# A change to a kernel

A Trainium2 kernel in Tile. Each change is traced through the code before it is run; then its result is given, and at the end why.

## The inputs

From the reference program:

~~~python
D_MODEL = 1024
BATCH = 1
SEQ = 1024
DEPTH = 2
DEC_BATCH = 8
DEC_SEQ = 16
PAST_LEN = 256
CHUNK = 64
Q_BLOCK = 128
D_POOL = D_MODEL // 2
POOL_WINDOWS = (2, 4, 8, 16)
N_POOL_GROUPS = 4
POOL_GROUP = D_POOL // N_POOL_GROUPS
POOL_HIST = max(POOL_WINDOWS) - 1
N_HEADS = 8
HEAD_DIM = 64
QK_DIM = 2 * HEAD_DIM
V_DIM = 2 * HEAD_DIM
Q_WIDTH = N_HEADS * QK_DIM
D_ATT = N_HEADS * V_DIM
ROPE_THETA = 10000.0
LN_EPS = 1e-5
RMS_EPS = 1e-5
ALPHA = (2 * DEPTH) ** 0.25
BETA = (8 * DEPTH) ** -0.25
IN_WIDTHS = (D_POOL, D_POOL, Q_WIDTH, Q_WIDTH, D_ATT, D_ATT, D_MODEL, D_MODEL)
IN_SPLITS = tuple(int(s) for s in np.cumsum(IN_WIDTHS)[:-1])
D_IN = sum(IN_WIDTHS)
kernel_name = "pool_diffattn_deepnorm_stream_step"
_drawn_inputs = setup_inputs
def setup_inputs(seed: int = 0) -> dict:
    key = jax.random.key(seed)
    ks = jax.random.split(key, 20)
    f32 = jnp.float32
    nrm = lambda k, shp: jax.random.normal(k, shp, f32)
    return {
        'x_prompt': nrm(ks[0], (BATCH, SEQ, D_MODEL)),
        'x_sample': nrm(ks[1], (DEC_BATCH, DEC_SEQ, D_MODEL)),
        'cache_k': nrm(ks[2], (DEPTH, DEC_BATCH, PAST_LEN, N_HEADS, QK_DIM)),
        'cache_v': nrm(ks[3], (DEPTH, DEC_BATCH, PAST_LEN, N_HEADS, V_DIM)),
        'state_pool': nrm(ks[4], (DEPTH, DEC_BATCH, POOL_HIST, D_POOL)),
        'ln_in_g': 1.0 + 0.02 * nrm(ks[5], (D_MODEL,)),
        'ln_in_b': 0.02 * nrm(ks[6], (D_MODEL,)),
        'w_in': nrm(ks[7], (DEPTH, D_MODEL, D_IN)) * D_MODEL ** -0.5,
        'w_pool': nrm(ks[8], (DEPTH, N_POOL_GROUPS, POOL_GROUP, POOL_GROUP)) * POOL_GROUP ** -0.5,
        'pool_scale': 1.0 + 0.02 * nrm(ks[9], (DEPTH, D_POOL)),
        'lambda_qk': 0.1 * nrm(ks[10], (DEPTH, 4, HEAD_DIM)),
        'subln_w': 1.0 + 0.02 * nrm(ks[11], (DEPTH, V_DIM)),
        'w_a': nrm(ks[12], (DEPTH, D_POOL, D_MODEL)) * (D_POOL ** -0.5) * BETA,
        'w_b': nrm(ks[13], (DEPTH, D_ATT, D_MODEL)) * (D_ATT ** -0.5) * BETA,
        'w_o': nrm(ks[14], (DEPTH, D_MODEL, D_MODEL)) * (D_MODEL ** -0.5) * BETA,
        'ln_g': 1.0 + 0.02 * nrm(ks[15], (DEPTH, D_MODEL)),
        'ln_b': 0.02 * nrm(ks[16], (DEPTH, D_MODEL)),
    }
def setup_inputs(seed=0):
    import zlib
    import numpy as np
    out = dict(_drawn_inputs(seed))
    spreads = {}
    factors = {'state_pool': 4.568,
     'ln_in_g': 2.679,
     'pool_scale': 23.392,
     'lambda_qk': 8.0,
     'subln_w': 54.395,
     'ln_in_b': 3.227}
    for name, (base, spread) in spreads.items():
        noise = np.random.default_rng([zlib.crc32(name.encode()), seed]).standard_normal(out[name].shape)
        drawn = base * np.exp(spread * noise) if base else spread * noise
        out[name] = __import__('jax').numpy.asarray(drawn.astype(out[name].dtype))
    for name, factor in factors.items():
        out[name] = (out[name] * factor).astype(out[name].dtype)
    return out
~~~

## The kernel

This version passes the check below. Parts that the changes do not touch are left out, as marked.

~~~python
import math
from contextlib import ExitStack
import numpy as np
import concourse.bass as bass
import concourse.tile as tile
from concourse import mybir
from concourse.masks import make_identity
from concourse._compat import with_exitstack
F32 = mybir.dt.float32
F32R = mybir.dt.float32r
AF = mybir.ActivationFunctionType
ALU = mybir.AluOpType
AX = mybir.AxisListType
P = 128
D = 1024
SEQ = 1024
DEPTH = 2
DB = 8
DS = 16
PAST = 256
T = SEQ + DB * DS
NT = T // P
NG = 3
GW = T // NG
H = 8
KD = D // P
HIST = 15
WINDOWS = (2, 4, 8, 16)
LN_EPS = 1e-5
RMS_EPS = 1e-5
ALPHA = (2 * DEPTH) ** 0.25
NEG = -1.0e30
U_PX, U_PG, U_Q, U_K, U_GA, U_GB, U_AG = 0, 4, 8, 16, 24, 32, 40
NU = 48
NB = 6
NW = 3
NS = 2
@with_exitstack
def trunk(ctx, tc, a):
    nc = tc.nc
    V, S, G, PE = nc.vector, nc.scalar, nc.gpsimd, nc.tensor
    dma = nc.sync.dma_start
    const = ctx.enter_context(tc.tile_pool(name="const", bufs=1))
    small = ctx.enter_context(tc.tile_pool(name="small", bufs=3))
    xp = ctx.enter_context(tc.tile_pool(name="xp", bufs=1))
    wp = ctx.enter_context(tc.tile_pool(name="wp", bufs=1))
    dram = ctx.enter_context(tc.tile_pool(name="dram", bufs=1, space=bass.MemoryType.DRAM))
    psum = ctx.enter_context(tc.tile_pool(name="psum", bufs=1, space=bass.MemoryType.PSUM))
    def dr(name, shape):
        return dram.tile(shape, F32, tag=name, name=name)
    def bank(tag):
        return psum.tile([P, 512], F32, tag=tag, name="ps_" + tag, bufs=2)
    turn = [0]
    def ps_any():
        turn[0] += 1
        return bank(("lin", "tr")[turn[0] % 2])
    def ps_two():
        return psum.tile([P, 2, 512], F32, tag="two", name="ps_two", bufs=2)
    pending = []
    def later(n, fn):
        pending.append([n, fn])
    def tick():
        due = []
        for e in pending:
            e[0] -= 1
            if e[0] <= 0:
                due.append(e)
        for e in due:
            pending.remove(e)
            e[1]()
    def flush():
        while pending:
            pending.pop(0)[1]()
    ident = const.tile([P, P], F32, name="ident")
    make_identity(nc, ident)
    mhalf = const.tile([P, 16], F32, name="mhalf")
    G.memset(mhalf, -0.5)
    cmask = const.tile([P, 2, P], F32, name="cmask")
    bdm = const.tile([P, 2], F32, name="bdm")
    sab = const.tile([P, 2], F32, name="sab")
    cfix = const.tile([P, 4, 16], F32, name="cfix")
    azt = const.tile([P, 2, 4, 64], F32, name="azt")
    G.memset(azt, 0.0)
    plan = []
    for l in range(DEPTH):
        for i in range(16):
            plan.append((a["wt"][l, U_Q + 2 * (i // 4) + (i % 2) + (U_K - U_Q if i % 4 >= 2 else 0)], KD, P))
        for u in range(2):
            for i in range(4):
                plan.append((a["wv"][l, u, i], 2, 512))
        for g in range(4):
            plan.append((a["wt"][l, U_PX + g], KD, P))
            plan.append((a["wt"][l, U_PG + g], KD, P))
        for d in range(KD):
            plan.append((a["wt"][l, U_GA + d], KD, P))
            plan.append((a["wa"][l, d], 4, P))
        for d in range(KD):
            plan.append((a["wt"][l, U_AG + d], KD, P))
        for d in range(KD):
            plan.append((a["wt"][l, U_GB + d], KD, P))
        for d in range(KD):
            plan.append((a["wb"][l, d], KD, P))
        for u in range(2):
            for i in range(4):
                plan.append((a["wo"][l, u, i], 2, 512))
    class Weights:
        def __init__(self):
            self.staged = {}
            self.ready = {}
            self.nload = 0
            self.nsplit = 0
            self.nfree = 0
            self.nget = 0
            self.lo_engine = V
            self.live = []
            self.limit = NB
        def load(self, upto):
            while self.nload < min(upto, len(plan), self.nsplit + NS):
                src, k, n = plan[self.nload]
                st = wp.tile([P, 1024], F32, tag="ws", name="ws", bufs=NS)
                dma(st[:, :k * n], src)
                self.staged[self.nload] = st
                self.nload += 1
        def fill(self):
            while self.nsplit < min(len(plan), self.nfree + self.limit):
                i = self.nsplit
                self.load(i + 1)
                _, k, n = plan[i]
                c = k * n
                st = self.staged.pop(i)
                if self.live.count(0) < NW:
                    self.live.append(0)
                    hi = wp.tile([P, 1024], F32R, tag="wh", name="wh", bufs=NW)
                    lo = wp.tile([P, 1024], F32R, tag="wl", name="wl", bufs=NW)
                else:
                    self.live.append(1)
                    hi = wp.tile([P, 1024], F32R, tag="fa", name="fa", bufs=NB - NW)
                    lo = wp.tile([P, 1024], F32R, tag="fb", name="fb", bufs=NB - NW)
                S.copy(hi[:, :c], st[:, :c])
                self.lo_engine.tensor_tensor(out=lo[:, :c], in0=st[:, :c], in1=hi[:, :c].bitcast(F32),
                                             op=ALU.subtract)
                self.ready[i] = (hi[:, :c].rearrange("p (k n) -> p k n", k=k),
                                 lo[:, :c].rearrange("p (k n) -> p k n", k=k))
                self.nsplit += 1
                later(1, lambda: self.load(len(plan)))
        def get(self):
            i = self.nget
            self.nget += 1
            return i, self.ready.pop(i)
        def free(self, n=1):
            self.nfree += n
            del self.live[:n]
            self.fill()
    W = Weights()
    def tmm_steps(ps, w, xh, xl, nk=KD):
        wh, wl = w
        for k in range(nk):
            yield lambda k=k: (
                PE.matmul(ps, wh[:, k, :], xh[:, k, :], start=(k == 0), stop=False),
                PE.matmul(ps, wh[:, k, :], xl[:, k, :], start=False, stop=False),
                PE.matmul(ps, wl[:, k, :], xh[:, k, :], start=False, stop=(k == nk - 1)))
    def tmm(*args, **kw):
        for f in tmm_steps(*args, **kw):
            f()
    def nmm(ps, pieces, lh, ll, kp=2):
        n = len(pieces)
        for i, (wh, wl) in enumerate(pieces):
            for j in range(kp):
                k = kp * i + j
                PE.matmul(ps, lh(k), wh[:, j, :], start=(k == 0), stop=False)
                PE.matmul(ps, lh(k), wl[:, j, :], start=False, stop=False)
                PE.matmul(ps, ll(k), wh[:, j, :], start=False, stop=(k == n * kp - 1))
    def x_slot(g, which):
        return xp.tile([P, KD, GW], F32R, tag=f"x{g}{which}", name=f"x{g}{which}")
    def to_T(xn, t, xT):
        g, o = divmod(t, 3)
        if xT[0][g] is None:
            xT[0][g] = x_slot(g, "h")
            xT[1][g] = x_slot(g, "l")
        ps = ps_two()
        for b in range(2):
            for j in range(4):
                k = 4 * b + j
                PE.transpose(ps[:, b, j * P:(j + 1) * P], xn[:, k * P:(k + 1) * P], ident)
            hi = xT[0][g][:, 4 * b:4 * b + 4, o * P:(o + 1) * P]
            lo = xT[1][g][:, 4 * b:4 * b + 4, o * P:(o + 1) * P]
            src = ps[:, b, :].rearrange("p (j t) -> p j t", j=4)
            S.copy(hi, src)
            V.tensor_tensor(out=lo, in0=src, in1=hi.bitcast(F32), op=ALU.subtract)
    def ln_scale(stats):
        mv = small.tile([P, 2], F32, tag="mv", name="mv")
        V.bn_aggr(out=mv, in_=stats)
        ve = small.tile([P, 1], F32, tag="ve", name="ve")
        V.tensor_scalar(out=ve, in0=mv[:, 1:2], scalar1=LN_EPS, scalar2=None, op0=ALU.add)
        rs = small.tile([P, 1], F32, tag="rs", name="rs")
        G.tensor_tensor(out=rs, in0=ve, in1=mhalf[:, 0:1], op=ALU.pow)
        return mv, rs
    def ln_norm(halves, mv, rs, pool, bufs):
        nm = small.tile([P, 1], F32, tag="nm", name="nm")
        V.scalar_tensor_tensor(out=nm, in0=mv[:, 0:1], scalar=-1.0, in1=rs, op0=ALU.mult, op1=ALU.mult)
        xn = pool.tile([P, D], F32, tag="xn", name="xn", bufs=bufs)
        for b in range(2):
            S.activation(out=xn[:, b * 512:(b + 1) * 512], in_=halves[b], func=AF.Identity, bias=nm, scale=rs)
        return xn
    def ln_affine(xn, gt, bt, eng):
        for b in range(2):
            c = slice(b * 512, (b + 1) * 512)
            eng[b].tensor_tensor(out=xn[:, c], in0=xn[:, c], in1=gt[:, c], op=ALU.mult)
            G.tensor_tensor(out=xn[:, c], in0=xn[:, c], in1=bt[:, c], op=ALU.add)
    def bcast(pool, src, tag):
        t = pool.tile([P, D], F32, tag=tag, name=tag)
        dma(t, src.to_broadcast([P, D]))
        return t
    x_d = [dr("x_d0", [T, D]), dr("x_d1", [T, D])]
    ctx.enter_context(tc.manual_schedule())
    def open_a1a(l):
        c = ctx.enter_context(ExitStack())
        return c, c.enter_context(tc.tile_pool(name=f"a1a_{l}", bufs=1, reuse_waits="tile"))
    opened = open_a1a(0)
    xT = ([None] * NG, [None] * NG)
    entry = ctx.enter_context(ExitStack())
    ep = entry.enter_context(tc.tile_pool(name="entry", bufs=1, side="right", reuse_waits="tile"))
    e_x, e_mv, e_xn = {}, {}, {}
    def e_load(t):
        if t < NT:
            e_x[t] = ep.tile([P, D], F32, tag="x", name="x", bufs=3)
            dma(e_x[t], a["x_prompt"][t * P:(t + 1) * P, :] if t < SEQ // P else a["x_sample"])
    for t in range(3):
        e_load(t)
    gt = bcast(ep, a["ln_in_g"], "gt")
    bt = bcast(ep, a["ln_in_b"], "bt")
    W.load(NS)
    dma(cmask, a["cmask"])
    dma(bdm, a["bdm"])
    dma(sab, a["sab"])
    dma(cfix, a["cfix"])
    def e_stats(t):
        x = e_x[t]
        st = small.tile([P, 2, 6], F32, tag="st", name="st")
        for b in range(2):
            V.bn_stats(out=st[:, b, :], in_=x[:, b * 512:(b + 1) * 512])
        e_mv[t] = ln_scale(st)
    def e_norm(t):
        x = e_x[t]
        e_xn[t] = ln_norm([x[:, :512], x[:, 512:]], *e_mv.pop(t), ep, 3)
        e_load(t + 3)
    def e_affine(t):
        ln_affine(e_xn[t], gt, bt, (V, V))
    def entry_steps():
        for n in range(NT + 3):
            if n < NT:
                e_stats(n)
            if 0 <= n - 1 < NT:
                e_norm(n - 1)
            if 0 <= n - 2 < NT:
                e_affine(n - 2)
            if n >= 3:
                dma(x_d[0][(n - 3) * P:(n - 2) * P, :], e_xn[n - 3])
                to_T(e_xn[n - 3], n - 3, xT)
                yield n - 3
    estep = entry_steps()
    def entry_upto(t):
        for r in estep:
            if r >= t:
                break
    tail = None
    for l in range(DEPTH):
        lam_init = 0.8 - 0.6 * math.exp(-0.3 * l)
        q_d = dr(f"q_d{l}", [2, 512, T])
        mt_d = dr(f"mt_d{l}", [KD, P, 2, T])
        g_d = dr(f"g_d{l}", [H, P, T])
        y_d = dr(f"y_d{l}", [H, P, T])
        kT = a["o_k"][l]
        v_o = a["o_v"][l]
        xh, xl = xT
        ap_ctx, ap = opened or open_a1a(l)
        opened = None
        cos = ap.tile([P, T], F32, name="cos")
        sin = ap.tile([P, T], F32, name="sin")
        def rope_chunk(hp, kind, w1, w2, g):
            sc = (0.125, 1.0)[kind]
            c0 = g * GW
            ps = ps_two()
            p1, p2 = ps[:, 0, :GW], ps[:, 1, :GW]
            tmm(p1, w1, xh[g], xl[g])
            tmm(p2, w2, xh[g], xl[g])
            cg, sg = cos[:, c0:c0 + GW], sin[:, c0:c0 + GW]
            tt = [ap.tile([P, GW], F32, tag=f"rt{j}", name=f"rt{j}", bufs=2) for j in range(4)]
            def evac():
                for j, (pp, cc) in enumerate(((p1, cg), (p1, sg), (p2, cg), (p2, sg))):
                    V.scalar_tensor_tensor(out=tt[j], in0=pp, scalar=sc, in1=cc, op0=ALU.mult, op1=ALU.mult)
                G.tensor_tensor(out=tt[0], in0=tt[0], in1=tt[3], op=ALU.subtract)
                G.tensor_tensor(out=tt[2], in0=tt[2], in1=tt[1], op=ALU.add)
                dst = q_d if kind == 0 else kT
                def store():
                    dma(dst[0, hp * P:(hp + 1) * P, c0:c0 + GW], tt[0])
                    dma(dst[1, hp * P:(hp + 1) * P, c0:c0 + GW], tt[2])
                later(1, store)
            return evac
        def rope_pair():
            return W.get()[1], W.get()[1]
        if l == 0:
            W.fill()
        pq, pk = rope_pair(), rope_pair()
        first = True
        for g, what in ((0, "qk"), (1, "qk"), (2, "qk")):
            if l == 0:
                entry_upto(3 * g + 2)
            if first:
                dma(cos, a["cos"])
                dma(sin, a["sin"])
                first = False
            for kind, pr in ((0, pq), (1, pk)):
                ev = rope_chunk(0, kind, *pr, g)
                if g == 2:
                    W.free(2)
                ev()
                tick()
        flush()
        if l == 0:
            entry.close()
        else:
            tail.close()
        for hp in range(1, H // 2):
            for kind in range(2):
                pr = rope_pair()
                for g in range(NG):
                    ev = rope_chunk(hp, kind, *pr, g)
                    if g == 2:
                        W.free(2)
                    ev()
                    tick()
        for u in range(2):
            pieces = [W.get()[1] for _ in range(4)]
            for t in range(NT):
                g, o = divmod(t, 3)
                ps = ps_any()
                nmm(ps, pieces, lambda k: xh[g][:, k, o * P:(o + 1) * P],
                    lambda k: xl[g][:, k, o * P:(o + 1) * P])
                if t == NT - 1:
                    W.free(4)
                vs = ap.tile([P, 512], F32, tag="vs", name="vs", bufs=2)
                S.copy(vs, ps)
                later(1, lambda t=t, u=u, vs=vs: dma(v_o[t * P:(t + 1) * P, u * 512:(u + 1) * 512], vs))
                tick()
        flush()
        ap_ctx.close()
        ap_ctx = ctx.enter_context(ExitStack())
        ap = ap_ctx.enter_context(tc.tile_pool(name=f"a1b_{l}", bufs=1, reuse_waits="tile"))
        lq = ap.tile([P, 4, 64], F32, tag="lq", name="lq")
        dma(lq.rearrange("p a b -> p (a b)"), a["lam"][l].to_broadcast([P, 256]))
        subc = small.tile([P, 1], F32, tag="subc", name="subc", bufs=2)
        dma(subc, a["subln"][l])
        psc = small.tile([P, 4], F32, tag="psc", name="psc", bufs=2)
        dma(psc, a["pscale"][l])
        yah = ap.tile([P, 4, T], F32R, name="yah")
        yal = ap.tile([P, 4, T], F32R, name="yal")
        nlam = small.tile([P, 1], F32, tag="nlam", name="nlam", bufs=2)
        sgn = small.tile([P, 1], F32, tag="sgn", name="sgn", bufs=2)
        def scalars():
            lpr = ap.tile([P, 2, 64], F32, tag="lpr", name="lpr")
            lqv = lq.rearrange("p (u v) b -> p u v b", v=2)
            V.tensor_tensor(out=lpr, in0=lqv[:, :, 0, :], in1=lqv[:, :, 1, :], op=ALU.mult)
            ls = small.tile([P, 2], F32, tag="ls", name="ls", bufs=1)
            V.tensor_reduce(out=ls, in_=lpr, axis=AX.X, op=ALU.add)
            le = small.tile([P, 2], F32, tag="le", name="le", bufs=1)
            S.activation(out=le, in_=ls, func=AF.Exp)
            lam = small.tile([P, 1], F32, tag="lamv", name="lamv", bufs=1)
            V.tensor_tensor(out=lam, in0=le[:, 0:1], in1=le[:, 1:2], op=ALU.subtract)
            V.tensor_scalar(out=nlam, in0=lam, scalar1=lam_init, scalar2=-1.0, op0=ALU.add, op1=ALU.mult)
            V.scalar_tensor_tensor(out=sgn, in0=nlam, scalar=sab[:, 1:2], in1=sab[:, 0:1], op0=ALU.mult,
                                   op1=ALU.add)
            V.tensor_scalar(out=subc, in0=subc, scalar1=0.5 * (1.0 - lam_init), scalar2=None, op0=ALU.mult)
            V.tensor_scalar(out=psc, in0=psc, scalar1=0.5, scalar2=None, op0=ALU.mult)
        later(1, scalars)
        UW = HIST + SEQ
        XW = UW + DB * (HIST + DS)
        def pool_mm(pg, pl, wpl, sg):
            for g in range(NG):
                c = slice(g * GW, (g + 1) * GW)
                ps = ps_any()
                PE.matmul(ps[:, :GW], wpl, pl[:, c], start=True, stop=True)
                V.scalar_tensor_tensor(out=sg[:, c], in0=ps[:, :GW], scalar=psc[:, pg:pg + 1], in1=sg[:, c],
                                       op0=ALU.mult, op1=ALU.mult)
                S.copy(yah[:, pg, c], sg[:, c])
                V.tensor_tensor(out=yal[:, pg, c], in0=sg[:, c], in1=yah[:, pg, c].bitcast(F32), op=ALU.subtract)
        todo_pool = None
        for pg in range(4):
            win = WINDOWS[pg]
            u = ap.tile([P, XW], F32, tag="u", name="u")
# ... lines 391 to 393 left out
            wpl = ap.tile([P, P], F32, tag="wpl", name="wpl", bufs=2)
            dma(wpl, a["wpool"][l, pg])
            w1 = W.get()[1]
            for g in range(NG):
                ps = ps_any()
                tmm(ps[:, :GW], w1, xh[g], xl[g])
                if g == 2:
                    W.free()
                n = GW if g < 2 else SEQ - 2 * GW
                S.copy(u[:, HIST + g * GW:HIST + g * GW + n], ps[:, :n])
                if g == 2:
                    S.copy(us[:, :, HIST:], ps[:, n:GW].rearrange("p (b s) -> p b s", b=DB))
                tick()
                if g == 1 and todo_pool:
                    pool_mm(*todo_pool)
            cur = u
            sh = 1
            while sh < win:
                nxt = ap.tile([P, XW], F32, tag=f"s{sh % 3}", name="sw")
# ... lines 413 to 416 left out
            sg = ap.tile([P, T], F32, tag="sg", name="sg")
            pl = ap.tile([P, T], F32, tag="pl", name="pl")
            w2 = W.get()[1]
            for g in range(NG):
                ps = ps_any()
                tmm(ps[:, :GW], w2, xh[g], xl[g])
                if g == 2:
                    W.free()
# ... lines 425 to 430 left out
            V.tensor_tensor(out=cur[:, HIST:HIST + win - 1], in0=cur[:, HIST:HIST + win - 1],
                            in1=cfix[:, pg, :win - 1], op=ALU.mult)
            V.scalar_tensor_tensor(out=pl[:, :SEQ], in0=cur[:, HIST:UW], scalar=1.0 / win, in1=u[:, HIST:UW],
                                   op0=ALU.mult, op1=ALU.subtract)
# ... lines 435 to 438 left out
        for d in range(KD):
            if d == 4:
                W.limit = NW
            w1 = W.get()[1]
            ths = []
            for g in range(NG):
                ps = ps_any()
                tmm(ps[:, :GW], w1, xh[g], xl[g])
                if g == 2:
                    W.free()
                th = ap.tile([P, GW], F32, tag="th", name="th", bufs=4)
                S.activation(out=th, in_=ps[:, :GW], func=AF.Tanh, scale=0.5)
                ths.append(th)
                tick()
                if d == 0 and g == 1:
                    pool_mm(*todo_pool)
            w2 = W.get()[1]
            for g in range(NG):
                c = slice(g * GW, (g + 1) * GW)
                ps = ps_any()
                tmm(ps[:, :GW], w2, yah[:, :, c], yal[:, :, c], nk=4)
                if g == 2:
                    W.free()
                V.scalar_tensor_tensor(out=ths[g], in0=ths[g], scalar=1.0, in1=ps[:, :GW], op0=ALU.add, op1=ALU.mult)
                later(2, lambda d=d, c=c, m=ths[g]: dma(mt_d[d, :, 1, c], m))
                tick()
        flush()
        ap_ctx.close()
        ap_ctx = ctx.enter_context(ExitStack())
        ap = ap_ctx.enter_context(tc.tile_pool(name=f"a2_{l}", bufs=1, reuse_waits="tile"))
        def st4():
            return ap.tile([P, 1024], F32, tag="st4", name="st4", bufs=2)
        def fx():
            return wp.tile([P, 1024], F32, tag="fa", name="fx", bufs=NB - NW)
        def filler():
            def unit_chunk(kind, d, w, g, free):
                ps = bank("lin")
                steps = list(tmm_steps(ps[:, :GW], w, xh[g], xl[g]))
                for i, f in enumerate(steps):
                    f()
                    if i < len(steps) - 1:
                        yield
                if free:
                    W.free()
                th = ap.tile([P, GW], F32, tag="th", name="th", bufs=3)
                S.activation(out=th, in_=ps[:, :GW], func=AF.Tanh, scale=0.5)
                c = slice(g * GW, (g + 1) * GW)
                if kind == 0:
                    V.scalar_tensor_tensor(out=th, in0=th, scalar=1.0, in1=ps[:, :GW], op0=ALU.add, op1=ALU.mult)
                dst = g_d[d, :, c] if kind == 0 else mt_d[d, :, 0, c]
                later(2, lambda: dma(dst, th))
                yield
            order = [(k, d) for k in range(2) for d in range(H)]
            tail = 3
            for kind, d in order[:-tail]:
                w = W.get()[1]
                for g in range(NG):
                    yield from unit_chunk(kind, d, w, g, g == NG - 1)
            ws = [(kind, d, W.get()[1]) for kind, d in order[-tail:]]
            for g in range(NG):
                for kind, d, w in ws:
                    yield from unit_chunk(kind, d, w, g, g == NG - 1)
                groups_done.append(g)
        groups_done = []
        heads = [dict() for _ in range(H + 1)]
        ITEMS = ["d", 0, 1, 2, 3, 4, 5, 6, 7]
        def prep_load(h, m):
            r0 = h * 64 + m * 32
            out = []
            for kind in range(2):
                stg = fx()
                src = q_d if kind == 0 else kT
                for dup in range(2):
                    for hf in range(2):
                        o = dup * 64 + hf * 32
                        dma(stg[o:o + 32, :], src[hf, r0:r0 + 32, :SEQ])
                out.append(stg)
            heads[h]["stg", m] = out
        def prep_split(h, m):
            def mk(name):
                if m == 0 and h % 2:
                    return wp.tile([P, SEQ], F32R, tag="fb", name=name, bufs=NB - NW)
                return ap.tile([P, SEQ], F32R, tag=f"{name}{m}", name=name)
            sq, sk = heads[h].pop(("stg", m))
            qs, kh, kl = mk("qs"), mk("kh"), mk("kl")
            S.copy(qs, sq)
            S.copy(kh, sk)
            V.tensor_tensor(out=qs[64:, :], in0=sq[64:, :], in1=qs[64:, :].bitcast(F32), op=ALU.subtract)
            (V if m else G).tensor_tensor(out=kl, in0=sk, in1=kh.bitcast(F32), op=ALU.subtract)
            heads[h][m] = (qs, kh, kl)
        def load_v(h, half):
            vt = ap.tile([P, 4, P], F32, tag="vt", name="vt", bufs=3)
            r = slice(half * 512, half * 512 + 512)
            dma(vt, v_o[r, h * P:(h + 1) * P].rearrange("(b p) v -> p b v", p=P))
            heads[h]["vt", half] = vt
        def load_dec(h):
            hd = heads[h]
            qn = ap.tile([P, P], F32, tag="qn", name="qn")
            kn = ap.tile([P, P], F32, tag="kn", name="kn")
# ... lines 538 to 540 left out
            vn = ap.tile([P, P], F32, tag="vn", name="vn")
            dma(vn, v_o[SEQ:, h * P:(h + 1) * P])
            hd["kc"] = []
            for g in range(2):
                kc = st4()
                dma(kc, a["ck"][l, h, :, 4 * g:4 * g + 4, :])
                hd["kc"].append(kc)
            hd["qkv"] = (qn, kn, vn)
        def mk_qz(h):
            qn = heads[h]["qkv"][0]
            qz = ap.tile([P, DB, 2, DS], F32, tag="qz", name="qz")
            for m in range(2):
                V.tensor_scalar(out=qz[:, :, m, :], in0=qn.rearrange("p (b s) -> p b s", b=DB),
                                scalar1=bdm[:, m:m + 1], scalar2=None, op0=ALU.mult)
            heads[h]["qz"] = qz
        def load_vc(h):
            heads[h]["vc"] = []
            for g in range(2):
                vc = fx()
                dma(vc, a["cv"][l, h, :, 4 * g:4 * g + 4, :])
                heads[h]["vc"].append(vc)
        def start_head(h):
            hd = heads[h]
            hd["osb"] = ap.tile([P, 9, P], F32, tag="osb", name="osb", bufs=2)
            hd["ss"] = small.tile([P, 9], F32, tag="ss", name="ss", bufs=2)
            hd["r1"] = small.tile([P, 9], F32, tag="r1", name="r1", bufs=2)
            G.memset(hd["r1"][:, 8:9], 1.0)
        def s1_tile(h, i):
            hd = heads[h]
            n = P * (i + 1)
            ql = slice(i * P, (i + 1) * P)
            ls_ = small.tile([P, 2], F32, tag="als", name="als", bufs=4)
            nm = small.tile([P, 2], F32, tag="anm", name="anm", bufs=4)
            if n <= 512:
                cw = max(n, 256)
                s = ps_two()
                for m in range(2):
                    qs, kh, kl = hd[m]
                    PE.matmul(s[:, m, :cw], qs[:, ql], kh[:, :cw], start=True, stop=False)
                    PE.matmul(s[:, m, :cw], qs[:, ql], kl[:, :cw], start=False, stop=True)
                V.memset(s[0:64, :, n - 64:n], NEG)
                V.tensor_reduce(out=nm, in_=s[:, :, :n], axis=AX.X, op=ALU.max, negate=True)
                p = ap.tile([P, 1024], F32, tag="p", name="p", bufs=3)
                pt = [p[:, m * 512:m * 512 + n] for m in range(2)]
# ... lines 585 to 587 left out
            else:
                c = n // 2
                pt, sps = [], []
                for m in range(2):
                    qs, kh, kl = hd[m]
                    s = ps_two()
                    for b in range(2):
                        kc = slice(b * c, b * c + c)
                        PE.matmul(s[:, b, :c], qs[:, ql], kh[:, kc], start=True, stop=False)
                        PE.matmul(s[:, b, :c], qs[:, ql], kl[:, kc], start=False, stop=True)
                    sps.append(s)
                for m in range(2):
                    s = sps[m]
                    V.memset(s[0:64, 1, c - 64:c], NEG)
                    V.tensor_reduce(out=nm[:, m:m + 1], in_=s[:, :, :c], axis=AX.XY, op=ALU.max, negate=True)
                    p = ap.tile([P, 1024], F32, tag="p", name="p", bufs=3)
                    S.activation(out=p[:, :n].rearrange("p (b c) -> p b c", b=2), in_=s[:, :, :c], func=AF.Exp,
                                 bias=nm[:, m:m + 1], accum_out=ls_[:, m:m + 1])
                    pt.append(p[:, :n])
            hd["P", i] = (pt, ls_)
        def mix_tile(h, i):
            hd = heads[h]
            pt, ls_ = hd["P", i]
            r2 = small.tile([P, 1], F32, tag="ar2", name="ar2")
            V.reciprocal(out=r2, in_=ls_[:, 1:2])
            cc = small.tile([P, 1], F32, tag="acc", name="acc")
            V.scalar_tensor_tensor(out=cc, in0=ls_[:, 0:1], scalar=nlam, in1=r2, op0=ALU.mult, op1=ALU.mult)
            V.scalar_tensor_tensor(out=pt[0], in0=pt[1], scalar=cc, in1=pt[0], op0=ALU.mult, op1=ALU.add)
            V.reciprocal(out=hd["r1"][:, i:i + 1], in_=ls_[:, 0:1])
        def s2a_tile(h, i):
# ... lines 618 to 620 left out
            for b0 in range(0, i + 1, 4):
                nn = min(4, i + 1 - b0)
                tr = bank("tr")
                for j in range(nn):
                    PE.transpose(tr[:, j * P:(j + 1) * P], p[:, (b0 + j) * P:(b0 + j + 1) * P], ident)
                at = ap.tile([P, 512], F32, tag="at", name="at", bufs=2)
                S.copy(at[:, :nn * P], tr[:, :nn * P])
                ats.append(at)
            hd["at", i] = ats
        def finish(hd, o_ps, i):
            V.tensor_copy(hd["osb"][:, i, :], o_ps)
            jk = ap.tile([P, P], mybir.dt.bfloat16, tag="jk", name="jk")
            S.activation(out=jk, in_=o_ps, func=AF.Square, accum_out=hd["ss"][:, i:i + 1])
        def s2b_tile(h, i):
            hd = heads[h]
            o_ps = bank("tr")[:, :P]
            for b in range(i + 1):
                PE.matmul(o_ps, hd["at", i][b // 4][:, (b % 4) * P:(b % 4 + 1) * P], hd["vt", b // 4][:, b % 4, :],
                          start=(b == 0), stop=(b == i))
            finish(hd, o_ps, i)
            del hd["P", i]
        def s1_dec(h):
            hd = heads[h]
            qn, kn, vn = hd["qkv"]
            qz = hd["qz"]
            sd = ps_two()
            for g in range(2):
                kc = hd["kc"][g]
                for j in range(4):
                    PE.matmul(sd[32 * j:32 * j + 32, g, :PAST],
                              qz[:, 4 * g + j].rearrange("p m s -> p (m s)"),
                              kc[:, j * PAST:(j + 1) * PAST], start=True, stop=True, tile_position=(0, 32 * j))
                PE.matmul(sd[:, g, PAST:PAST + P],
                          qz[:, 4 * g:4 * g + 4].rearrange("p b m s -> p (b m s)"), kn, start=True, stop=True)
            V.tensor_tensor(out=sd[:, :, PAST:PAST + P], in0=sd[:, :, PAST:PAST + P], in1=cmask, op=ALU.add)
            dnm = small.tile([P, 2], F32, tag="dnm", name="dnm")
            V.tensor_reduce(out=dnm, in_=sd[:, :, :PAST + P], axis=AX.X, op=ALU.max, negate=True)
            dls = small.tile([P, 2], F32, tag="dls", name="dls")
            pd = ap.tile([P, 1024], F32, tag="p", name="p", bufs=3)
# ... lines 660 to 664 left out
        def mix_dec(h):
            pdv, dls = heads[h]["pd"]
            rr = small.tile([P, 2], F32, tag="drc", name="drc")
            V.reciprocal(out=rr, in_=dls)
            V.tensor_scalar(out=rr, in0=rr, scalar1=sgn, scalar2=None, op0=ALU.mult)
            for g in range(2):
                V.tensor_scalar(out=pdv[:, g, :], in0=pdv[:, g, :], scalar1=rr[:, g:g + 1], scalar2=None,
                                op0=ALU.mult)
        def s2a_dec(h):
            pdv, _ = heads[h]["pd"]
            atl = ap.tile([P, DB * DS], F32, tag="atl", name="atl")
            heads[h]["atl"] = atl
            for g in range(2):
                tr = bank("tr")
                for j in range(3):
                    PE.transpose(tr[:, j * P:(j + 1) * P], pdv[:, g, j * P:(j + 1) * P], ident)
                tv = tr[:, :2 * P].rearrange("p (k u e m s) -> p k u e s m", k=2, u=2, e=2, m=2)
                for k in range(2):
# ... lines 683 to 688 left out
        def s2b_dec(h):
# ... lines 690 to 692 left out
            for uu in range(4):
                PE.matmul(o_ps[32 * uu:32 * uu + 32, :], atl[:, 32 * uu:32 * uu + 32], vn, start=True, stop=False,
                          tile_position=(0, 32 * uu))
            for k in range(2):
                for e in range(2):
                    for uu in range(4):
                        g, u = divmod(uu, 2)
                        vcv = hd["vc"][g].rearrange("p (j k v) -> p j k v", j=4, k=2)
                        PE.matmul(o_ps[32 * uu:32 * uu + 32, :],
                                  azt[:, k, uu, e * 32:e * 32 + 32], vcv[:, 2 * u + e, k, :],
                                  start=False, stop=(k == 1 and e == 1), tile_position=(0, 32 * uu))
            finish(hd, o_ps, 8)
        def post_a(h):
            hd = heads[h]
            r1, ss, osb = hd["r1"], hd["ss"], hd["osb"]
            f = small.tile([P, 9], F32, tag="wv_", name="wv_", bufs=2)
            V.tensor_tensor(out=f, in0=r1, in1=r1, op=ALU.mult)
            V.tensor_tensor(out=f, in0=f, in1=ss, op=ALU.mult)
            V.tensor_scalar(out=f, in0=f, scalar1=1.0 / P, scalar2=RMS_EPS, op0=ALU.mult, op1=ALU.add)
            G.tensor_tensor(out=f, in0=f, in1=mhalf[:, :9], op=ALU.pow)
            G.tensor_tensor(out=f, in0=f, in1=r1, op=ALU.mult)
            G.tensor_tensor(out=osb, in0=osb, in1=f.unsqueeze(2).to_broadcast([P, 9, P]), op=ALU.mult)
        def post_b(h, g, direct=False):
            osb = heads[h]["osb"]
            c = slice(g * GW, (g + 1) * GW)
            gsb = heads[h].pop(("gsb", g))
            tr = bank("tr")
            for j in range(3):
                PE.transpose(tr[:, j * P:(j + 1) * P], osb[:, 3 * g + j, :], ident)
            ysb = ap.tile([P, GW], F32, tag="th", name="ysb", bufs=3)
            V.scalar_tensor_tensor(out=ysb, in0=tr[:, :GW], scalar=subc, in1=gsb, op0=ALU.mult, op1=ALU.mult)
            if direct:
                y_hilo(h, g, ysb)
            else:
                dma(y_d[h, :, c], ysb)
        yh, yl = [None] * NG, [None] * NG
        yst = {}
        def g_load(h, g):
            t = ap.tile([P, GW], F32, tag="gsb", name="gsb", bufs=2)
            dma(t, g_d[h, :, g * GW:(g + 1) * GW])
            heads[h]["gsb", g] = t
        def y_load(h, n, g):
            t = fx()
            tv = t[:, :n * GW].rearrange("p (a t) -> p a t", a=n)
            dma(tv, y_d[h:h + n, :, g * GW:(g + 1) * GW].rearrange("h p t -> p h t"))
            yst[h, g] = (tv, n)
        def y_hilo(h, g, src, n=1):
            if yh[g] is None:
                yh[g] = x_slot(g, "h")
                yl[g] = x_slot(g, "l")
            hi, lo = yh[g][:, h:h + n, :], yl[g][:, h:h + n, :]
            if n == 1:
                hi, lo = yh[g][:, h, :], yl[g][:, h, :]
            S.copy(hi, src)
            V.tensor_tensor(out=lo, in0=src, in1=hi.bitcast(F32), op=ALU.subtract)
        def y_split(h, g):
            tv, n = yst.pop((h, g))
            y_hilo(h, g, tv, n) if n > 1 else y_hilo(h, g, tv[:, 0])
        STEPS = [(3, 3), (1, 1), (1, 1), (1, 1), (2, 2), (2, 2, 2), (3, 3), (3, 5), (3, 6)]
        posted = []
        def attention():
            def s2a(h, i):
                s2a_dec(h) if i == "d" else s2a_tile(h, i)
            def s2b(h, i):
                s2b_dec(h) if i == "d" else s2b_tile(h, i)
            def mix(h, i):
                mix_dec(h) if i == "d" else mix_tile(h, i)
# ... lines 760 to 836 left out
        def y_step():
            if ylive and ylive[0][2] <= 0:
                h, g, _ = ylive.pop(0)
                y_split(h, g)
            for e in ylive:
                e[2] -= 1
            if ytodo and len(ylive) < 3:
                (h, n), g = ytodo[0]
                if g in groups_done and h + n - 1 in posted and len(posted) >= H - 1:
                    ytodo.pop(0)
                    y_load(h, n, g)
                    ylive.append([h, g, 2])
        fil = filler()
        att = attention()
        W.lo_engine = G
        W.limit = NW
# ... lines 853 to 863 left out
        W.lo_engine = V
        W.limit = NB
# ... lines 866 to 884 left out
        cp = tail.enter_context(tc.tile_pool(name=f"cp_{l}", bufs=1, side="right", reuse_waits="tile"))
        zb = cp.tile([P, 3, 512], F32, name="zb")
        stats = cp.tile([P, NT, 2, 6], F32, name="stats")
        bc_ctx = ctx.enter_context(ExitStack())
        bp = bc_ctx.enter_context(tc.tile_pool(name=f"bc_{l}", bufs=1, reuse_waits="tile"))
        mg = bp.tile([P, KD, T], F32, name="mg")
        b_ctx = bc_ctx.enter_context(ExitStack())
        ap = b_ctx.enter_context(tc.tile_pool(name=f"b_{l}", bufs=1, reuse_waits="tile"))
        chunks = [(d, g) for d in range(KD) for g in range(NG)]
        gates = {}
        def g_load_(n):
            if n < len(chunks):
                d, g = chunks[n]
                t = ap.tile([P, 2, GW], F32, tag="mt", name="mt", bufs=3)
                dma(t, mt_d[d, :, :, g * GW:(g + 1) * GW])
                gates[n] = t
# ... lines 901 to 921 left out
        ap = c_ctx.enter_context(tc.tile_pool(name=f"c_{l}", bufs=1, reuse_waits="tile"))
        last = l == DEPTH - 1
        xT = ([None] * NG, [None] * NG)
        dst = a["o_y"] if last else x_d[1]
        za = xp.tile([P, 6, 512], F32, tag="x2h", name="za")
        cs = [(u, t) for u in range(2) for t in range(NT)]
        zs, ms, mvs, xns = {}, {}, {}, {}
        def z_load(n):
            if n < len(cs):
                u, t = cs[n]
                z = (za[:, t, :] if t < 6 else zb[:, t - 6, :]) if u == 0 else \
                    cp.tile([P, 512], F32, tag="z1", name="z1", bufs=2)
                dma(z, x_d[l][t * P:(t + 1) * P, u * 512:(u + 1) * 512])
                zs[u, t] = z
        def m_split(n):
            if n < len(cs):
                u, t = cs[n]
                out = []
                for kk in range(2):
                    h_ = ap.tile([P, 4, P], F32R, tag="mh", name="mh", bufs=3)
                    l_ = ap.tile([P, 4, P], F32R, tag="ml", name="ml", bufs=2)
# ... lines 943 to 948 left out
        def norm_step(t):
            xns[t] = ln_norm([zs.pop((0, t)), zs.pop((1, t))], *mvs.pop(t), cp, 2)
        def affine_step(t):
            ln_affine(xns[t], gt, bt, (V, G))
            later(1, lambda: dma(dst[t * P:(t + 1) * P, :], xns[t]))
        def t_step(t):
            if not last:
                to_T(xns[t], t, xT)
        z_load(0)
        gt = bcast(cp, a["ln_g"][l], "gt")
        bt = bcast(cp, a["ln_b"][l], "bt")
# ... lines 960 to 997 left out
    def cols(c0, n):
        return w_in[..., c0:c0 + n]
    def tiles(w):
        n = w.shape[-1] // P
        return w.reshape(DEPTH, KD, P, n, P).transpose(0, 3, 2, 1, 4)
    def rope_tiles(w):
        w = w.reshape(DEPTH, KD, P, 4, 2, 2, 2, 32)
        return w.transpose(0, 3, 6, 2, 1, 4, 5, 7).reshape(DEPTH, 8, P, KD, P)
    def nat(w):
        w = w.reshape(DEPTH, 4, 2, P, 2, 512)
        return f(w.transpose(0, 4, 1, 3, 2, 5)).reshape(DEPTH, 2, 4, P, 1024)
# ... lines 1009 to 1023 left out
    st = np.asarray(inp["state_pool"]).reshape(DEPTH, DB, HIST, 4, P)
# ... lines 1025 to 1035 left out
def _constants():
    half = 32
    inv = np.float32(10000.0) ** (-np.arange(half, dtype=np.float32) / np.float32(half))
    pos = np.concatenate([np.arange(SEQ), np.tile(PAST + np.arange(DS), DB)]).astype(np.float32)
    ang = (pos[None, :] * inv.astype(np.float32)[:, None]).astype(np.float32)
    r = {}
    r["cos"] = np.tile(np.cos(ang).astype(np.float32), (4, 1))
    r["sin"] = np.tile(np.sin(ang).astype(np.float32), (4, 1))
# ... lines 1044 to 1059 left out
_OUTS = {
# ... lines 1061 to 1066 left out
def kernel(**inputs):
# ... lines 1068 to 1072 left out
    for n, arr in arrays.items():
        aps[n] = nc.dram_tensor(n, arr.shape, mybir.dt.from_np(arr.dtype), kind="ExternalInput").ap()
    for n, shape in _OUTS.items():
        aps[n] = nc.dram_tensor(n, shape, F32, kind="ExternalOutput").ap()
# ... lines 1077 to 1092 left out
~~~

## The check

Each version is built for the chip and then run in the instruction-level simulator with its race detector on. The run must end, and the outputs must be finite and agree with the reference within bounds. A version can fail by a data race, a semaphore race, a deadlock, NaN or inf, wrong values, a read of memory that it has not written, or a refusal by the build. The simulator fills memory that was never written with NaN and refuses most reads of bytes that still belong to an earlier tile. Tile gives a tile its slot at its first write; tiles of one tag take their slots in the order in which the code first writes them, while other ready work may be reordered; a deadlock over slots is found when the kernel is built.

## Change 1, to the kernel above

~~~diff
--- before.py
+++ after.py
@@ -121,8 +121,8 @@
                 dma(st[:, :k * n], src)
                 self.staged[self.nload] = st
                 self.nload += 1
-        def fill(self):
-            while self.nsplit < min(len(plan), self.nfree + self.limit):
+        def fill(self, upto=1 << 30):
+            while self.nsplit < min(len(plan), self.nfree + self.limit, upto):
                 i = self.nsplit
                 self.load(i + 1)
                 _, k, n = plan[i]
@@ -172,19 +172,20 @@
                 PE.matmul(ps, ll(k), wh[:, j, :], start=False, stop=(k == n * kp - 1))
     def x_slot(g, which):
         return xp.tile([P, KD, GW], F32R, tag=f"x{g}{which}", name=f"x{g}{which}")
-    def to_T(xn, t, xT):
+    def to_T(xn, t, xT, one=None):
         g, o = divmod(t, 3)
         if xT[0][g] is None:
             xT[0][g] = x_slot(g, "h")
             xT[1][g] = x_slot(g, "l")
-        ps = ps_two()
+        two = None if one else ps_two()
         for b in range(2):
+            ps = one() if one else two[:, b, :]
             for j in range(4):
                 k = 4 * b + j
-                PE.transpose(ps[:, b, j * P:(j + 1) * P], xn[:, k * P:(k + 1) * P], ident)
+                PE.transpose(ps[:, j * P:(j + 1) * P], xn[:, k * P:(k + 1) * P], ident)
             hi = xT[0][g][:, 4 * b:4 * b + 4, o * P:(o + 1) * P]
             lo = xT[1][g][:, 4 * b:4 * b + 4, o * P:(o + 1) * P]
-            src = ps[:, b, :].rearrange("p (j t) -> p j t", j=4)
+            src = ps.rearrange("p (j t) -> p j t", j=4)
             S.copy(hi, src)
             V.tensor_tensor(out=lo, in0=src, in1=hi.bitcast(F32), op=ALU.subtract)
     def ln_scale(stats):
@@ -227,42 +228,57 @@
             dma(e_x[t], a["x_prompt"][t * P:(t + 1) * P, :] if t < SEQ // P else a["x_sample"])
     for t in range(3):
         e_load(t)
-    gt = bcast(ep, a["ln_in_g"], "gt")
-    bt = bcast(ep, a["ln_in_b"], "bt")
+    gt = ep.tile([P, D], F32, name="gt")
+    bt = ep.tile([P, D], F32, name="bt")
+    dma(gt[0:1, :], a["ln_in_g"])
+    dma(bt[0:1, :], a["ln_in_b"])
+    ones = ep.tile([1, P], F32, name="ones")
+    G.memset(ones, 1.0)
     W.load(NS)
-    dma(cmask, a["cmask"])
-    dma(bdm, a["bdm"])
-    dma(sab, a["sab"])
-    dma(cfix, a["cfix"])
-    def e_stats(t):
+    for dst in (gt, bt):
+        for b in range(2):
+            ps = ps_any()
+            c = slice(b * 512, (b + 1) * 512)
+            PE.matmul(ps, ones, dst[0:1, c], start=True, stop=True)
+            S.copy(dst[:, c], ps)
+    def e_norm(t):
         x = e_x[t]
         st = small.tile([P, 2, 6], F32, tag="st", name="st")
         for b in range(2):
             V.bn_stats(out=st[:, b, :], in_=x[:, b * 512:(b + 1) * 512])
-        e_mv[t] = ln_scale(st)
-    def e_norm(t):
-        x = e_x[t]
-        e_xn[t] = ln_norm([x[:, :512], x[:, 512:]], *e_mv.pop(t), ep, 3)
-        e_load(t + 3)
+        e_xn[t] = ln_norm([x[:, :512], x[:, 512:]], *ln_scale(st), ep, 6)
     def e_affine(t):
         ln_affine(e_xn[t], gt, bt, (V, V))
-    def entry_steps():
-        for n in range(NT + 3):
+    def e_turn(t):
+        to_T(e_xn[t], t, xT, ps_any)
+        later(4, lambda: dma(x_d[0][t * P:(t + 1) * P, :], e_xn[t]))
+    e_norm(0)
+    e_norm(1)
+    e_affine(0)
+    e_norm(2)
+    e_affine(1)
+    e_turn(0)
+    e_affine(2)
+    W.fill(2)
+    e_load(3)
+    W.fill(3)
+    e_turn(1)
+    e_turn(2)
+    e_load(4)
+    W.fill(4)
+    e_load(5)
+    def entry_rest():
+        for n in range(3, NT + 2):
             if n < NT:
-                e_stats(n)
-            if 0 <= n - 1 < NT:
-                e_norm(n - 1)
-            if 0 <= n - 2 < NT:
-                e_affine(n - 2)
-            if n >= 3:
-                dma(x_d[0][(n - 3) * P:(n - 2) * P, :], e_xn[n - 3])
-                to_T(e_xn[n - 3], n - 3, xT)
-                yield n - 3
-    estep = entry_steps()
-    def entry_upto(t):
-        for r in estep:
-            if r >= t:
-                break
+                e_norm(n)
+                e_load(n + 3)
+            if 3 <= n - 1 < NT:
+                e_affine(n - 1)
+            if n - 2 >= 3:
+                e_turn(n - 2)
+            yield
+    estep = entry_rest()
+    next(estep)
     tail = None
     for l in range(DEPTH):
         lam_init = 0.8 - 0.6 * math.exp(-0.3 * l)
@@ -277,12 +293,14 @@
         opened = None
         cos = ap.tile([P, T], F32, name="cos")
         sin = ap.tile([P, T], F32, name="sin")
-        def rope_chunk(hp, kind, w1, w2, g):
+        def rope_chunk(hp, kind, w1, w2, g, between=None):
             sc = (0.125, 1.0)[kind]
             c0 = g * GW
             ps = ps_two()
             p1, p2 = ps[:, 0, :GW], ps[:, 1, :GW]
             tmm(p1, w1, xh[g], xl[g])
+            if between:
+                between()
             tmm(p2, w2, xh[g], xl[g])
             cg, sg = cos[:, c0:c0 + GW], sin[:, c0:c0 + GW]
             tt = [ap.tile([P, GW], F32, tag=f"rt{j}", name=f"rt{j}", bufs=2) for j in range(4)]
@@ -299,23 +317,30 @@
             return evac
         def rope_pair():
             return W.get()[1], W.get()[1]
-        if l == 0:
-            W.fill()
+        def rope_table(g):
+            c = slice(g * GW, (g + 1) * GW)
+            dma(cos[:, c], a["cos"][:, c])
+            dma(sin[:, c], a["sin"][:, c])
+        rope_table(0)
         pq, pk = rope_pair(), rope_pair()
-        first = True
-        for g, what in ((0, "qk"), (1, "qk"), (2, "qk")):
-            if l == 0:
-                entry_upto(3 * g + 2)
-            if first:
-                dma(cos, a["cos"])
-                dma(sin, a["sin"])
-                first = False
+        for g in range(NG):
             for kind, pr in ((0, pq), (1, pk)):
-                ev = rope_chunk(0, kind, *pr, g)
+                between = (lambda: next(estep, None)) if l == 0 else None
+                ev = rope_chunk(0, kind, *pr, g, between)
                 if g == 2:
                     W.free(2)
                 ev()
+                if between:
+                    between()
                 tick()
+                if kind == 0 and g + 1 < NG:
+                    rope_table(g + 1)
+            if l == 0 and g == 1:
+                W.fill()
+                dma(cmask, a["cmask"])
+                dma(bdm, a["bdm"])
+                dma(sab, a["sab"])
+                dma(cfix, a["cfix"])
         flush()
         if l == 0:
             entry.close()
~~~

### Trace

1. Hunks in order.
 - `fill(self, upto=...)`: adds a cap on `nsplit`. Tags ws, wh, wl, fa, fb.
 - `to_T(..., one=None)`: takes one bank per half from `one()` (tags lin/tr) in place of the two-bank tile.
 - gt/bt: a row DMA, `ones` [1,128], four PE matmuls through `ps_any`, and `S.copy`. The constant DMAs move later.
 - `e_stats` merges into `e_norm`; tag xn goes from 3 to 6 slots; `e_load` leaves `e_norm`.
 - `e_turn`: transposes, and the x_d[0] store is deferred by `later(4, ...)`.
 - `entry_rest` yields once for each n in 3..10, with one `next(estep)` before the layer loop.
 - `rope_chunk` gains `between`; cos/sin load by thirds; `W.fill()` and the cmask, bdm, sab and cfix loads come after g == 1.

2. Is there space for three more xn slots? xp holds six tags of 8*384*4 = 12288, so 73728. wp is 14*4096 = 57344. a1a is cos+sin 9216, rt 8*1536 = 12288, vs 4096, so 25600. entry is x 12288, gt+bt 8192, xn 24576, ones 512, so 45568. Together that is 202240. const adds 512+64+1024+32+32+256+2048 = 3968, and the printed small tags about 2048: 208256. The Trainium skill's SBUF page gives about 208 KiB usable, or 212992. The margin is about 4,600 bytes. The printed a2 phase adds up to about 212608 and builds, so this total fits.

3. Is the broadcast legal and fully written? `PE.matmul(ps, ones, dst[0:1, c], start=True, stop=True)` has K=1, M=128, N=512 in fp32, one full bank, with start set. Row 0 is written by the DMA and `ones` by G.memset, both before the read. ACT then writes all 128 rows of gt/bt, and the overwrite of row 0 follows the matmul that reads it through the tracked dependence and through ps itself. Four `ps_any` tiles use the lin and tr slots twice each, and each is read at once. Values are g*1.0. This closes.

4. Are the transposes addressed rightly? With `one`, half b takes its own [P,512] tile; four 128-column transposes fill it, and `src` covers 4*128 columns. In the other branch `two[:, b, :]` is the former slice. Both banks are copied and subtracted before the next use of the tag in program order. Nothing wrong here.

5. Are the weights ready for `rope_pair()`? `W.fill(2)`, `W.fill(3)` and `W.fill(4)` split indices 0..3. `pq, pk` take four. live reaches 4: three in wh/wl and one in fa/fb. `W.fill()` after g == 1 adds indices 4 and 5, which is six, within NB. `W.free(2)` at g == 2 then continues as before. Counts agree.

6. Are the x slots safe? Tag x has 3. Loads 0..2 are first; `e_load(3)` follows `e_norm(0)`, `e_load(4)` and `e_load(5)` follow the norms of 1 and 2. In `entry_rest` trip n, `e_norm(n)` precedes `e_load(n + 3)`. Every reuse follows the last reader. Good.

7. Are the x groups complete when the rope reads them? Trip n=3 runs before the loop. g0/q takes n=4 and 5, g0/k takes 6 and 7, g1/q takes 8 and 9, g1/k takes 10. Turn 5 is in n=7, before g=1 starts; turn 8 is in n=10, before g=2. `xh[g]` reads the list at that moment. Group data is ready.

8. Can xn rotate over six slots when the store is deferred? Slots: xn0, xn1 and xn2 before the loop; xn3 in the first `next(estep)`; xn4 in the first `between` of g0/q; xn5 in the second. All six are held. Each of the turns 0, 1, 2 has queued `later(4, lambda: dma(x_d[0]..., e_xn[t]))`. The only ticks come at the end of each kind. Tick 1, after g0/q, lowers those counters from 4 to 3. In g0/k the first `between` runs n=6, so `e_norm(6)` first writes the seventh xn. Its slot must come from xn0, yet xn0's store is emitted only at tick 4, after g1/k. No flush lies between.

9. Could the store be issued ahead of that activation? The code runs under `tc.manual_schedule()`, and the kernel's `later` device places DMAs by program position. If the written order holds, the slot request for xn6 meets six live tiles, none released, since a release depends on all accessors and one of xn0's is still to come.

10. Would the engines escape the wait anyway? Following the queues: ACT stands at the `S.activation` writing xn6, waiting for store 0. In the same trip `e_turn(4)` puts its `S.copy` behind that activation; VectorE's subtract into lo needs the copied hi. VectorE is strict FIFO by the Trainium skill's TensorE page, so the g0/k `evac` multiplies stand behind that subtract. GpSimd's rope subtract/add waits for them, and the `store()` on the sync queue at tick 2 waits for GpSimd. Store 0 is queued on sync after it. Thus store 0 waits for ACT and ACT waits for store 0: a closed cycle, independent of timing.

11. Would later trips be any better? n=7 asks for the slot of xn1 and n=8 for xn2, with their stores also due at tick 4. Tick 2 is after n=7, tick 3 after n=9. The count fails for each of these, so the miss is not one position.

12. Remaining places. cos/sin thirds: `rope_table(0)` precedes g=0, and thirds 1 and 2 are issued after the q part of the preceding g, so each is written before its read. cmask, bdm, sab, cfix are first read in a1b or later, after their loads. For l = 1 `between` is None, and group 2 of layer 0's entry is exhausted by then. `entry.close()` follows `flush()`, so the stores are emitted before the pool closes. Row shapes of `a["ln_in_g"]` rest on `_layout`, which is left out; the former broadcast of it is consistent with [1, D].

13. Weighing. Space, broadcast, transposes, weights and tables close. The one fault is tag xn: seven tiles are asked of six slots while the first still has an unissued reader, and the engine queues close the loop. Some doubt stays only in whether the scheduler would lift the ready store forward under the manual schedule. The forecast is a slot deadlock, found at the build.

Verdict before the run: it deadlocks (chance of passing: 9 in 100).

### Result

The version deadlocked.

~~~text
DeadlockException: Deadlock detected!
Tile xn_430 (needed by I-431, InstActivation from kernel.py::204) is waiting for a slot of tag 'xn' (without tag= or offset=, a tile's tag is its name) of pool 'entry' (bufs=6); all of that tag's slots are held by xn_134, xn_148, xn_166, xn_258, xn_307, xn_361.
If the tiles on a line above must be live at the same time, raise bufs= for their tag or give some of them another tag.
  line 1102, in kernel: with tile.TileContext(nc) as tc:
~~~

## Trying a fix

Step 8 found it: xn_430, written by I-431, is the seventh xn, from `e_norm(6)`; the six holders named, xn_134 to xn_361, are tiles 0 to 5. Stores 0, 1 and 2 must be issued by tick 1, so the delay in `e_turn` has to be 1.

~~~diff
--- before.py
+++ after.py
@@ -252,5 +252,5 @@
     def e_turn(t):
         to_T(e_xn[t], t, xT, ps_any)
-        later(4, lambda: dma(x_d[0][t * P:(t + 1) * P, :], e_xn[t]))
+        later(1, lambda: dma(x_d[0][t * P:(t + 1) * P, :], e_xn[t]))
     e_norm(0)
     e_norm(1)
~~~

Tick 1, after g0/q, now issues stores 0 to 3 ahead of `e_norm(6)`, `e_norm(7)` and `e_norm(8)`, the only reuses of six slots. Stores 0 to 2 precede the first rope store on the sync queue and need only finished affines. No tile or byte is added. What remains is a fault hidden so far, such as the broadcast values. Passing is likely. Chance of passing: 87 in 100.

The patched version passed the check.

The pass confirms that issuing stores 0 to 2 at tick 1 frees the slots in time; the patched version was not run on a chip. The patch cures the fault and keeps every part of the change but the longer delay of the stores. "Stores 0, 1 and 2 must be issued by tick 1" is false of store 2: `e_norm(8)` runs after tick 2. A direct `dma` in `e_turn` is another possible place.

## Why change 1 failed

The rule that decides the case is the one in steps 9 and 10: Tile releases a tile's slot only after all accessors of that tile, and under `tc.manual_schedule()`, which keeps each engine's written order, an accessor cannot run ahead of the write that needs the slot if it, or an instruction ahead of it on its own engine's queue, depends on that write.

Before the change, `bufs=3` was enough because `entry_steps` issued each store directly, before the next norm took that slot.

On a chip. The build stops while the instructions are being ordered, so no program exists and nothing reaches a chip.

The trace in hindsight. Step 8 decided it, and the message shows the same count. Steps 9 and 10 give the mechanism, and step 11's ticks recount correctly. The result settles the doubt of steps 9 and 13 whether the scheduler might lift the store forward: it did not. The space sum of step 2, with `small` only estimated, is supported by the patched version, which keeps the same entry tiles. Step 12 rested on the left-out `_layout` for the row shapes; the patched version keeps those loads and passes, so it supports that too.

To carry over. When a change delays a tile's last reader through a counter such as `later(n, ...)` under a manual schedule, count, from that tile on and with it included, how many tiles of that tag are first written before the tick that emits the reader. A number that does not exceed `bufs` is safe as far as this reader goes; a larger one deadlocks if the slots are all still held and the reader, as in step 10, is queued behind work that waits for the slot.
